# A change to a kernel

A Trainium2 kernel in raw Bass. Each change is traced through the code before it is run; then its result is given, and at the end why.

## The inputs

From the reference program:

~~~python
D_MODEL = 1024
BATCH = 1
SEQ = 2048
DEPTH = 1
D_MIX = D_MODEL
DN_WIDTH = D_MIX // 2
DN_HEADS = 4
DN_HEAD_DIM = DN_WIDTH // DN_HEADS
DN_CONV = 4
DN_CHUNK = 64
CF_WIDTH = D_MIX - DN_WIDTH
CF_KERNEL = 31
IN_COLS = 4 * DN_WIDTH + 2 * DN_HEADS + 2 * CF_WIDTH
N_GROUPS = 8
EXPERTS_PER_GROUP = 8
N_EXPERTS = N_GROUPS * EXPERTS_PER_GROUP
TOP_K = 2
D_EXPERT = D_MODEL // 2
MOE_BLOCK = 128
EPS = 1e-6
N_MOD = 6
kernel_name = "hybrid_deltanet_conformer_hmoe_block"
F32 = jnp.float32
_drawn_inputs = setup_inputs
def setup_inputs(seed: int = 0) -> dict:
    key = jax.random.key(seed)
    ks = jax.random.split(key, 32)
    L, D = DEPTH, D_MODEL
    nrm = lambda k, shape, s: jax.random.normal(k, shape, F32) * s
    gain = lambda k, shape: 1.0 + 0.02 * jax.random.normal(k, shape, F32)
    dt = jnp.exp(jax.random.uniform(ks[7], (L, DN_HEADS), F32) * (math.log(0.1) - math.log(1e-3)) + math.log(1e-3))
    return {
        "x": nrm(ks[0], (BATCH, SEQ, D), 1.0),
        "c": nrm(ks[1], (BATCH, D), 1.0),
        "w_ada": nrm(ks[2], (L, D, N_MOD * D), 0.5 * D ** -0.5),
        "b_ada": nrm(ks[3], (L, N_MOD * D), 0.02),
        "norm_pre_mix": gain(ks[4], (L, D)),
        "norm_post_mix": gain(ks[5], (L, D)),
        "w_in": nrm(ks[6], (L, D, IN_COLS), D ** -0.5),
        "dn_conv_w": nrm(ks[8], (L, DN_CONV, 3 * DN_WIDTH), DN_CONV ** -0.5),
        "dn_a_log": jnp.log(jax.random.uniform(ks[9], (L, DN_HEADS), F32, 1.0, 16.0)),
        "dn_dt_bias": dt + jnp.log(-jnp.expm1(-dt)),
        "dn_norm_w": gain(ks[10], (L, DN_HEAD_DIM)),
        "cf_pw1_b": nrm(ks[11], (L, 2 * CF_WIDTH), 0.02),
        "cf_dw_w": nrm(ks[12], (L, CF_KERNEL, CF_WIDTH), CF_KERNEL ** -0.5),
        "cf_dw_b": nrm(ks[13], (L, CF_WIDTH), 0.02),
        "cf_ln_w": gain(ks[14], (L, CF_WIDTH)),
        "cf_ln_b": nrm(ks[15], (L, CF_WIDTH), 0.02),
        "w_out": nrm(ks[16], (L, D_MIX, D), D_MIX ** -0.5),
        "norm_pre_ffn": gain(ks[17], (L, D)),
        "norm_post_ffn": gain(ks[18], (L, D)),
        "w_router_group": nrm(ks[19], (L, D, N_GROUPS), D ** -0.5),
        "b_router_group": nrm(ks[20], (L, N_GROUPS), 0.01),
        "w_router_expert": nrm(ks[21], (L, D, N_EXPERTS), D ** -0.5),
        "b_router_expert": nrm(ks[22], (L, N_EXPERTS), 0.01),
        "w_gate": nrm(ks[23], (L, N_EXPERTS, D, D_EXPERT), D ** -0.5),
        "w_up": nrm(ks[24], (L, N_EXPERTS, D, D_EXPERT), D ** -0.5),
        "w_down": nrm(ks[25], (L, N_EXPERTS, D_EXPERT, D), D_EXPERT ** -0.5),
    }
def setup_inputs(seed=0):
    import zlib
    import numpy as np
    out = dict(_drawn_inputs(seed))
    spreads = {}
    factors = {'cf_ln_b': 2.693, 'norm_post_ffn': 8.0, 'b_router_expert': 2.887}
    for name, (base, spread) in spreads.items():
        noise = np.random.default_rng([zlib.crc32(name.encode()), seed]).standard_normal(out[name].shape)
        drawn = base * np.exp(spread * noise) if base else spread * noise
        out[name] = __import__('jax').numpy.asarray(drawn.astype(out[name].dtype))
    for name, factor in factors.items():
        out[name] = (out[name] * factor).astype(out[name].dtype)
    return out
~~~

## The kernel

This version passes the check below. Parts that the changes do not touch are left out, as marked.

~~~python
import itertools
from contextlib import ExitStack
import numpy as np
import concourse.bass as bass
from concourse import mybir
from concourse.alu_op_type import AluOpType as ALU
P = 128
SEQ, D = 2048, 1024
NCH = SEQ // P
KD = D // P
HEADS, HD = 4, 128
DNW = HEADS * HD
# ... lines 13 to 23 left out
DE = 512
KE = DE // P
EPS = 1e-6
ROOT_D = float(D) ** 0.5
HB = P // 2
PAIRS = NE // 2
GROUPS, EACH = 11, 4
FULL = 9
LONG, SHORT = 2 * GROUPS, EACH * GROUPS
POS = LONG + SHORT
SHORTS = [j for j in range(SHORT) if j < EACH * FULL or j % EACH != EACH - 1]
QB = P // 4
STEPS = 2 * SEQ // HB + GROUPS + len(SHORTS) - GROUPS
I_START = POS
I_SHORT = I_START + LONG + 1
I_STEP = I_SHORT + SHORT
I_COLS = I_STEP + STEPS + 1
# ... lines 41 to 43 left out
ADA = 6 * D // 512
ADA_FIRST = 4
ADA_EARLY = ADA - 2
PT = 32
# ... lines 48 to 53 stand in the diff
SLOT = 3 * KD * DE
FORCED = float(1 << 18)
FIRST_RANK, LAST_RANK = GROUPS, NE - 1
F32, BF16, I32, U32 = mybir.dt.float32, mybir.dt.bfloat16, mybir.dt.int32, mybir.dt.uint32
# ... lines 58 to 64 left out
CH_LNW, CH_LNB = CH_DWB + CFG, CH_DWB + 2 * CFG
CH_COLS = CH_DWB + 3 * CFG
C_ID, C_UI, C_US, C_LS, C_ONE, C_LV = 0, 1, 2, 3, 4, 5
# ... lines 68 to 80 left out
    seen, at = {}, {}
    for h, half in BLOCKS:
        way = (side_at(src, h, half), side_at(dst, h, half))
        at[h, half] = (way[0], seen.get(way, 0))
# ... lines 85 to 94 left out
def build_mixer(nc, t, r, dram):
    sems = []
    with ExitStack() as own:
        def sb(name, shape, dt=F32):
            return own.enter_context(nc.sbuf_tensor(name, shape, dt))
        def sem(name):
            sems.append(nc.alloc_semaphore(name))
            return sems[-1]
# ... lines 103 to 114 left out
        x1 = sb("x1", [P, D])
# ... lines 116 to 154 left out
        def ps(name, shape):
            return own.enter_context(nc.psum_tensor(name, shape, F32))
# ... lines 157 to 168 left out
        (x_loaded, x_ss, x_var, x_rstd, xn_ready, xnT_ps, hT_ready) = map(sem, (
            "x_loaded", "x_ss", "x_var", "x_rstd", "xn_ready", "xnT_ps", "hT_ready"))
        (cfa_ps, cfb_ps, q_ps, k_ps, v_ps, z_ps) = map(sem, (
            "cfa_ps", "cfb_ps", "q_ps", "k_ps", "v_ps", "z_ps"))
        (cfa_evac, cfb_evac, q_evac, k_evac, v_evac, z_evac) = map(sem, (
            "cfa_evac", "cfb_evac", "q_evac", "k_evac", "v_evac", "z_evac"))
        halo_dn, halo_cf, glu_done, cf_tap, dn_tap, z_ready = map(sem, (
            "halo_dn", "halo_cf", "glu_done", "cf_tap", "dn_tap", "z_ready"))
        (ba_biased, ba_neg, ba_exp, ba_ln, beta_den, softplus, g_ready, gU_ready, dec_ps, gates_ps,
         dec_exp, gates_exp, EU_masked, EU_ready) = map(sem, (
            "ba_biased", "ba_neg", "ba_exp", "ba_ln", "beta_den", "softplus", "g_ready", "gU_ready",
            "dec_ps", "gates_ps", "dec_exp", "gates_exp", "EU_masked", "EU_ready"))
        (qkv_act, qk_sq, kr_ps, vr_ps, ssq_ps, ssn_ready, ssk_ready, ssk_eps, k_copied, kdec_ready,
         k_scale, sqk_ready, vs_ready, kk_ps, attn_ps, KT_ready, attnT_ready) = map(sem, (
            "qkv_act", "qk_sq", "k_rows_ps", "v_rows_ps", "ssq_ps", "ssn_ready", "ssk_ready", "ssk_eps",
            "k_copied", "kdec_ready", "k_scale", "sqk_ready", "vs_ready", "kk_ps", "attn_ps", "KT_ready", "attnT_ready"))
        (strict_ready, g0_ready, v0_ready, d0_ps, d0_ready, el_ps, v_ready, dn_ready, p6_ps, p6_ready, n6_ps,
         m_ready) = map(sem, (
            "strict_ready", "g0_ready_", "v0_ready", "d0_ps", "d0_ready", "elimination_ps", "v_ready_", "dn_ready",
            "p6_ps", "p6_ready", "n6_ps", "m_ready"))
        (kS_ps, eS_ready, x_ready, oS_ps, vn_ps, vn_ready, oa_ps, dS_ps, S_decayed, S_ready, o_step, o_ss, o_rs,
         o_gated, oT_ps, oT_ready) = map(sem, (
            "kS_ps", "eS_ready", "xv_ready", "oS_ps", "vn_ps", "vn_ready", "oa_ps", "dS_ps", "S_decayed", "S_ready",
            "o_step", "o_ss", "o_rs", "o_gated", "oT_ps", "oT_ready"))
        csum_half, csum_ready, vsum_half, vsum_ready = map(sem, (
            "channel_sum_half", "channel_sum", "square_sum_half", "square_sum"))
        (mean_ps, xc_ready, xc_sq, var_ps, lnr_var, lnr_ready, lnd_ready, lnr_ps, cfn_ready, cf_ready) = map(sem, (
            "mean_ps", "xc_ready", "xc_sq", "var_ps", "lnr_var", "lnr_ready", "lnd_ready", "lnr_ps", "cfn_ready",
            "cf_ready"))
        (xr_loaded, mix_ps, mix_ss, mix_var, mix_rstd, mix_normed, x1_ready, x1_ss, x1_var, x1_rstd,
         h2n_ready, x1_out, h2n_out, h2T_ps, h2T_ready, lg_ps, lg_ready, lg_out, o_den, consts_set) = map(sem, (
            "xr_loaded", "mix_ps", "mix_ss", "mix_var", "mix_rstd", "mix_normed", "x1_ready", "x1_ss",
            "x1_var", "x1_rstd", "h2n_ready", "x1_out", "h2n_out", "h2T_ps", "h2T_ready", "lg_ps",
            "lg_ready", "lg_out", "o_den", "consts_set"))
        inverse_step = sem("inverse_step")
        choice_step, early_in = sem("choice_step"), sem("early_logits_in")
        params_in, rows_in, late_in, bias_in, vector_once, tensor_once, scalar_once = map(sem, (
            "params_in", "rows_in", "late_params_in", "bias_in", "vector_once", "tensor_once", "scalar_once"))
        ONCE = {name: (signal, n + 1) for signal, names in (
            (vector_once, ("bias_cleared", "selc_set", "masks_placed", "masks_set", "adab_set", "params_set", "scale1_0", "scale1_1",
                           "scale2_0", "scale2_1", "early_tot", "picked", "first_ready", "h2T_late")),
            (tensor_once, ("adab_ps", "early_ps", "picked_ps")), (scalar_once, ("c_silu", "decay_exp")))
            for n, name in enumerate(names)}
        wa_in = [sem(f"w_ada_in{n}") for n in range(ADA_FIRST)]
        win_in = [sem(f"w_in_in{n}") for n in range(6)]
        wout_in = [sem("w_out_in0"), sem("w_out_in1")]
        ada_ps, part_read, sum_ps, sum_read, g2_out = map(sem, (
            "ada_ps", "ada_part_read", "ada_sum_ps", "ada_sum_read", "g2_out"))
        ident = t.cst[:, C_ID, :]
# ... lines 218 to 222 left out
        x1d = dram["x1"].rearrange("(n p) d -> n p d", p=P)
# ... lines 224 to 234 left out
        def _(sp):
# ... lines 236 to 238 left out
            def load_xr(i):
# ... lines 240 to 242 left out
                sp.dma_start(x1[:], chunk(xd, i)).then_inc(xr_loaded, 16)
            def stores(i):
                sp.wait_ge(x1_ready, i + 1)
                sp.dma_start(chunk(x1d, i), x1[:]).then_inc(x1_out, 16)
# ... lines 247 to 263 left out
            for n, (first, last) in enumerate(WIN_PARTS):
# ... lines 265 to 269 left out
                sp.dma_start(t.win[:, :, first:last], dram["w_in"][:, :, first:last]).then_inc(win_in[n], 16)
# ... lines 271 to 296 left out
            sp.dma_start(t.ids0, dram["ids"]).then_inc(early_in, 16)
# ... lines 298 to 310 left out
        def _(pe):
# ... lines 312 to 442 left out
            def first_transposes(i):
                pe.wait_ge(g0_ready, i + 1)
                pe.sem_inc(inverse_step, 1)
# ... lines 446 to 733 left out
        def _(act):
# ... lines 735 to 738 left out
            def front_hT(j, first=0, last=KD):
                act.wait_ge(xnT_ps, j + 1)
                act.wait_ge(z_ps, j)
                for k in range(first, last):
                    ins = act.activation(hT[:, k, :], pj[1 - k // 4][:, k % 4, :], ACT.Identity, bias=t.B1[:, k:k + 1],
                                         scale=t.A1[:, k:k + 1])
# ... lines 745 to 807 left out
            def ln_act(i, first=0, last=CFG, routed=None):
                act.wait_ge(cfn_ready, i + 1)
                act.wait_ge(lg_ps, i if routed is None else routed)
                for g in range(first, last):
                    ins = act.activation(mixT[:, HEADS + g, :], xc[:, g, :], ACT.Silu,
                                         bias=t.chp[:, CH_LNB + g:CH_LNB + g + 1],
                                         scale=t.chp[:, CH_LNW + g:CH_LNW + g + 1])
# ... lines 815 to 833 left out
            def last_p_evac(i):
                act.wait_ge(p6_ps, i + 1)
                act.wait_ge(n6_ps, i)
                act.activation(P6[rows(1), :, :], b5[rows(1), 0:2, :].rearrange("p a (b c) -> p (a b) c", b=2),
                               ACT.Copy, scale=-1.0).then_inc(p6_ready, 1)
# ... lines 839 to 850 left out
            def x1_squares(i):
                act.wait_ge(x1_ready, i + 1)
                act.activation(junk[:], x1[:], ACT.Square, accum_out=ss2).then_inc(x1_ss, 1)
            def h2(i, first=0, last=KD):
                act.wait_ge(h2T_ps, i + 1)
                for k in range(first, last):
                    ins = act.activation(mixT[:, k, :], wideT[:, k, :], ACT.Identity, bias=t.B2[:, k:k + 1],
                                         scale=t.A2[:, k:k + 1])
                if last == KD:
                    ins.then_inc(h2T_ready, 1)
            def h2_half(i):
                act.wait_ge(h2T_ps, i + 1)
                for k in range(KD // 2):
                    ins = act.activation(mixT[:, k, :], wideT[:, k, :], ACT.Identity, bias=t.B2[:, k:k + 1],
                                         scale=t.A2[:, k:k + 1])
                ins.then_inc(h2T_ready, 1)
            def h2_aside(i, first, last):
# ... lines 868 to 870 left out
                for k in range(first, last):
                    ins = act.activation(glut_zn[:, k, :], pj[k // 4][:, k % 4, :], ACT.Identity, bias=t.B2[:, k:k + 1],
                                         scale=t.A2[:, k:k + 1])
# ... lines 874 to 999 left out
            front_gates(0)
            front_hT(1)
            ada_evac(5)
            front_decays(0)
            turn(0, False, True, True)
            act.wait_ge(sum_read, ADA_EARLY)
            with act.Fori(1, NCH - 2) as i:
                turn(i, True, True, True)
            turn(NCH - 2, True, True, False)
            last_turn(NCH - 1)
        @block.gpsimd
        def _(pool):
            def rsqrt_row(src, mid, dst, after, var, done, j):
                pool.wait_ge(after, j + 1)
                pool.tensor_tensor(mid, src, eps_d, ALU.add).then_inc(var, 1)
                pool.wait_ge(var, j + 1)
# ... lines 1016 to 1076 left out
            def ln_rstd(i):
# ... lines 1078 to 1081 left out
                pool.tensor_tensor(lnd, ident, lnr[:].to_broadcast([P, P]), ALU.mult).then_inc(lnd_ready, 1)
# ... lines 1083 to 1148 left out
        def _(dve):
# ... lines 1150 to 1303 left out
            def h2(i):
# ... lines 1305 to 1400 left out
            def pick_first():
# ... lines 1402 to 1407 left out
                dve.tensor_scalar(first_at[0:NE, :], first_pick[0:NE, :], first_rank[0:NE, :], None, ALU.is_equal).then_inc(vector_once, 1)
            def place_first():
                dve.wait_ge(*ONCE["picked_ps"])
                dve.wait_ge(*ONCE["picked"])
                dve.tensor_copy(r.first[:], e_ids).then_inc(vector_once, 1)
# ... lines 1413 to 1453 left out
            LATE, FIRST_LATE, LAST_LATE = 27, 20, 30
# ... lines 1455 to 1457 left out
            dve.tensor_reduce(selc[:], ident[:, 0:P:PT], AXX, ALU.add).then_inc(vector_once, 1)
# ... lines 1459 to 1513 left out
def load_long(eng, r, dram, m, expert, u):
    dst = r.longdn[u][:] if m == 2 else r.longgu[u][:, m * KD:(m + 1) * KD, :]
    eng.dma_start(dst.rearrange("p k f -> p (k f)"), weights_of(dram, m, expert)).then_inc(r.long_in[m][u], 16)
# ... lines 1517 to 1523 left out
def routing_programs(r, t, dram):
    def sem(name):
        return t.ctx.enter_context(t.nc.semaphore(name))
# ... lines 1527 to 1543 left out
    ge, eq, ohg, sel, oh1, oh2, ew, gs, tot, W = c.ge, c.eq, c.ohg, c.sel, c.oh1, c.oh2, c.ew, c.gs, c.tot, c.W
# ... lines 1545 to 1556 left out
    dk2, rowf, stepf, idf = (in_slot(2, NCH) for _ in range(4))
# ... lines 1558 to 1566 left out
    step, shifted, gexp, need_e2, e2, m_ready, rank_ps, perm_ready, order_ps, diag_ready, base_ps = map(
        sem, ("route_step", "group_shifted", "group_exp", "gap_ready", "gap_exp", "choices_ready",
              "rank_ps", "perm_ready", "order_ps", "diag_ready", "base_ps"))
    where_ready, row_made, step_pool, step_dve, table_ps, rankers_set = map(sem, (
        "where_ready", "row_made", "step_made_pool", "step_made_dve", "table_ps", "rankers_set"))
    info_ready, ready = sem("info_ready"), sem("route_ready")
    begun_ready, short_ps = sem("begun_ready"), sem("short_ps")
    setup_set, counts_bf, sums_step, sums_ready = map(sem, ("setup_set", "counts_in_bf16", "sums_step", "sums_ready"))
# ... lines 1575 to 1581 left out
    away = in_slot(len(turns_act), STEPS + 2)
    negid = in_slot(2, NCH)
    step_away, step_act, negid_set = sem("steps_away_made"), sem("step_made_act"), sem("minus_id_set")
    def route_sync(sp):
        sp.wait_ge(info_ready, 1)
        short = short_expert(sp, r, 1)
        for m in range(3):
            sp.wait_ge(r.short_in[m], 16)
# ... lines 1590 to 1595 stand in the diff
        pool.memset(rank_at[:], -1.0)
        for row, (narrow, half, wide) in ((widths, (QB, HB, P - QB)), (recips, (128.0, 64.0, 128.0 / 3)), (least, (1.0, 1.0, 1.0)),
                                          (lane_of, (AT_WIDTH, 2 * AT_WIDTH, 3 * AT_WIDTH + AT_ROW))):
            long, short = in_groups(row)
            pool.memset(long[:, :, 0], float(wide))
            pool.memset(long[:, :, 1], float(half) + (2.0 * AT_ROW if row is lane_of else 0.0))
            pool.memset(short[:, :, 0], float(narrow))
            pool.memset(short[:, 0:FULL, 1:], float(half))
            pool.memset(short[:, FULL:, 1:EACH - 1], float(half))
            pool.memset(short[:, FULL:, EACH - 1], 0.0 if row is least else float(half))
# ... lines 1606 to 1608 left out
        pool.memset(lanes[:, FULL:, EACH - 1], -float(AT_STEP)).then_inc(setup_set, 1)
# ... lines 1610 to 1617 left out
        pool.memset(r.xg[:], 0.0).then_inc(r.cleared, 1)
# ... lines 1619 to 1625 left out
        pool.wait_ge(ready, 1)
        pool.wait_ge(r.cleared, 1)
        pool.indirect_dma_start(out=r.xg[:], out_offset=None, in_=dram["h2"],
                                in_offset=bass.IndirectOffsetOnAxis(ap=r.tok[:, 0:1], axis=0),
                                bounds_check=SEQ - 1, oob_is_err=False).then_inc(r.x_in, 16)
    def route_scalar(act):
# ... lines 1632 to 1637 left out
        for a, places in enumerate(ACT_AT):
            own_turns = [(a * len(places) + m, PIECE * a + n) for m, n in enumerate(places)]
            for m, n in own_turns:
                act.activation(away[:, m, :], srow[:], ACT.Abs, bias=stepf[:, n // NCH, n % NCH:n % NCH + 1],
                               scale=-1.0).then_inc(step_away, 1)
            for m, n in own_turns:
                act.wait_ge(step_away, m + 1)
                act.activation(stepoh[:, n, :], away[:, m, :], ACT.Relu, bias=idf[:, n // NCH, n % NCH:n % NCH + 1],
                               scale=negid[:, n // NCH, n % NCH:n % NCH + 1]).then_inc(step_act, 1)
    def route_tensor(pe):
# ... lines 1648 to 1657 left out
        for half in range(2):
# ... lines 1659 to 1664 left out
        pe.matmul(ip[0:1, POS:POS + STEPS + 1], begun[:], t.cst[:, C_ID, 0:STEPS + 1], start=True, stop=True).then_inc(short_ps, 1)
# ... lines 1666 to 1669 left out
        for n in range(2 * NCH):
# ... lines 1671 to 1673 left out
            if n in turns_pool:
                pe.wait_ge(step_pool, turns_pool.index(n) + 1)
            elif n in turns_act:
                pe.wait_ge(step_act, turns_act.index(n) + 1)
            else:
                pe.wait_ge(step_dve, turns_dve.index(n) + 1)
# ... lines 1680 to 1683 left out
    def route_vector(dve):
        count = [0]
        def then(ins):
            count[0] += 1
            ins.then_inc(step, 1)
            dve.wait_ge(step, count[0])
# ... lines 1690 to 1712 left out
        dve.tensor_scalar(perm[0:NE, :], rank_at[0:NE, :], rankcol[0:NE, :], None,
                          ALU.is_equal).then_inc(perm_ready, 1)
        dve.wait_ge(order_ps, 1)
        dve.wait_ge(perm_ready, 1)
        dve.tensor_copy(r.info[0:1, 0:POS], ip[0:1, 0:POS]).then_inc(info_ready, 1)
# ... lines 1718 to 1741 left out
        dve.tensor_copy(r.info[0:1, I_START:I_SHORT], starts[0:1, :]).then_inc(info_ready, 1)
        dve.tensor_copy(r.info[0:1, I_SHORT:I_STEP], from_one[0:1, LONG:]).then_inc(info_ready, 1)
# ... lines 1744 to 1748 left out
        dve.tensor_scalar(r.info[0:1, I_STEP:I_STEP + STEPS + 1], ip[0:1, POS:POS + STEPS + 1], -1.0, None, ALU.add).then_inc(info_ready, 1)
# ... lines 1750 to 1773 left out
        dve.scalar_tensor_tensor(rowf[:], done_rows, float(QB), ranki[:], ALU.mult, ALU.add).then_inc(where_ready, 1)
        dve.wait_ge(where_ready, 1)
        rows_of = rowf[:].rearrange("p k t -> p (k t)")
        def row_onehots(first):
            dve.tensor_tensor(rowoh[:, first:first + PIECE, :], over_heads(rowio[:], PIECE),
                              over_cols(rows_of[:, first:first + PIECE], P), ALU.is_equal).then_inc(row_made, 1)
# ... lines 1780 to 1783 left out
        for first in range(0, 2 * NCH, PIECE):
            row_onehots(first)
            for n in turns_dve:
                if first <= n < first + PIECE:
# ... lines 1788 to 1792 left out
        then(dve.reciprocal(r.wts[:, :, 0], gs))
        then(dve.tensor_tensor(r.wts[:, :, 1], r.wts[:, :, 0], ew, ALU.mult))
        dve.wait_ge(info_ready, 4)
        dve.wait_ge(table_ps, 1)
        then(dve.tensor_scalar(free[:], tb[:, 0:STEPS + 2], 0.0, float(FREE_ROW + 1), ALU.is_equal, ALU.mult))
        then(dve.scalar_tensor_tensor(r.ids[:].bitcast(I32), tb[:, 0:STEPS + 2], -1.0, free[:], ALU.add, ALU.add))
# ... lines 1799 to 1807 stand in the diff
            return own.enter_context(nc.sbuf_tensor(name, shape, dt))
        def sem(name):
            return t.ctx.enter_context(nc.semaphore(name))
        xg, xT = r.xg, t.scratch[:, 0:D].rearrange("p (k c) -> p k c", k=KD)
        y, hs = t.scratch[:, D:2 * D], t.scratch[:, 2 * D:2 * D + DE]
        hT = t.scratch[:, 2 * D + DE:2 * D + 2 * DE].rearrange("p (k c) -> p k c", k=KE)
        gcol, scol = r.gcol, sb("scatter_rows", [P, 1], U32)
        gu_ps, x_ps, y_ps = (own.enter_context(nc.psum_tensor(n, [P, 2, DE], F32)) for n in ("gate_up_ps", "xT_ps", "y_ps"))
# ... lines 1816 to 1818 left out
        hp = own.enter_context(nc.psum_tensor("hidT_ps", [P, KE, P], F32))
        yp = [y_ps[:, n, :] for n in range(2)]
        moe_ps = [gu_ps, x_ps, y_ps]
        cleared, gcol_set, x_in = r.cleared, r.gcol_set, r.x_in
        (scol_set, y_out, xT_ps, xT_ready, gate_done, up_done, silu_done, hid_ready,
         hidT_done, hidT_ready, y0_done, y1_done, y0_ready, y1_ready) = map(sem, (
            "scatter_rows_set", "y_out", "xT_done", "xT_ready", "gate_done",
            "up_done", "silu_done", "hid_ready", "hidT_done", "hidT_ready", "y0_done", "y1_done", "y0_ready",
# ... lines 1827 to 1832 stand in the diff
        junk2 = xT[:].rearrange("p k c -> p (k c)")
# ... lines 1834 to 1849 stand in the diff
        x1d = dram["x1"].rearrange("(n p) d -> p n d", p=P)
        od = dram["out"].rearrange("o (n p) d -> (o n) p d", p=P)
        ident = t.cst[:, C_ID, :]
        SIDES = ((slice(0, QB), (slice(QB, HB), slice(HB, HB + QB), slice(HB + QB, P))), (slice(0, HB), (slice(HB, P),)))
        def start_of(eng, a):
            return eng.value_load(r.info[0:1, bass.ds(a + I_START, 1)], min_val=0, max_val=STEPS)
        def end_of(eng, a):
# ... lines 1857 to 1863 stand in the diff
            route_sync(sp)
            freed = (gate_done, up_done, y1_done)
            def behind(n, following, next_short, v, a=None, u=None):
                end = sp.value_load(r.info[0:1, bass.ds(following + I_SHORT, 1)], min_val=1, max_val=STEPS)
                short = short_expert(sp, r, next_short)
                if a is not None:
                    last, long = end_of(sp, a), long_expert(sp, r, a + 2)
                for m in range(3):
                    sp.wait_ge(r.short_in[m], 16 * (n + 2))
                    sp.wait_ge(freed[m], end)
                    if a is not None:
                        sp.wait_ge(freed[m], last)
# ... lines 1876 to 1881 left out
            with sp.Fori(0, FULL - 1) as g:
# ... lines 1883 to 1886 left out
            for n in range(EACH * (FULL - 1), len(SHORTS) - 2):
                g, e = divmod(SHORTS[n], EACH)
                u = 0 if e == 0 else 1 if SHORTS[n + 1] // EACH > g else None
                if u is not None and 2 * g + u + 2 < LONG:
# ... lines 1891 to 1915 stand in the diff
            route_gpsimd(pool)
            info_known(pool)
            steps = steps_of(pool)
            def gather(s):
                pool.wait_ge(x_in, 16 * s)
                pool.wait_ge(xT_ps, 2 * s)
                pool.tensor_copy(gcol[:], r.tok[:, bass.ds(s, 1)]).then_inc(gcol_set, 1)
                pool.wait_ge(gcol_set, s)
                pool.wait_ge(cleared, 1)
                pool.indirect_dma_start(out=xg[:], out_offset=None, in_=dram["h2"],
                                        in_offset=bass.IndirectOffsetOnAxis(ap=gcol[:], axis=0),
                                        bounds_check=s + (SEQ - 1), oob_is_err=False).then_inc(x_in, 16)
            def scatter(s):
                pool.wait_ge(y_out, 16 * s)
                pool.tensor_copy(scol[:], r.ids[:, bass.ds(s, 1)]).then_inc(scol_set, 1)
                pool.wait_ge(scol_set, s + 1)
                pool.wait_ge(y0_ready, s + 1)
                pool.wait_ge(y1_ready, s + 1)
                pool.wait_ge(cleared, 1)
# ... lines 1935 to 1944 stand in the diff
            pool.wait_ge(y_out, 16 * steps)
            pool.wait_ge(hp_set, 1)
            for n in range(NCH):
                c = slice(n, n + 1)
# ... lines 1949 to 1951 left out
                pool.tensor_tensor(crs[:, c], cvar[:, c], hp2[:, 0:1], ALU.pow).then_inc(rs_done, 1)
        @block.tensor
        def _(pe):
            def x_transposes(s, half):
                if half == 0:
                    pe.wait_ge(x_in, 16 * (s + 1))
# ... lines 1958 to 1961 left out
                mm.then_inc(xT_ps, 1)
# ... lines 1963 to 2002 left out
            with pe.Fori(0, LONG // 2) as i:
                for u in range(2):
                    first, end = start_of(pe, 2 * i + u), end_of(pe, 2 * i + u)
# ... lines 2006 to 2016 left out
                        down(s, u, v, 0)
                        down(s, u, v, 1)
            for n in range(BUSY_LAST):
# ... lines 2020 to 2032 stand in the diff
        def _(act):
            def x_evac(s):
                act.wait_ge(xT_ps, 2 * (s + 1))
                act.wait_ge(up_done, s)
                for k in range(KD):
                    ins = act.activation(xT[:, k, :], xp[k // 4][:, k % 4, :], ACT.Identity,
                                         bias=t.B2[:, k:k + 1], scale=t.A2[:, k:k + 1])
                ins.then_inc(xT_ready, 1)
            def x_evac_first():
                act.wait_ge(xT_ps, 1)
                for k in range(KD // 2):
                    ins = act.activation(xT[:, k, :], xp[0][:, k, :], ACT.Identity, bias=t.B2[:, k:k + 1], scale=t.A2[:, k:k + 1])
# ... lines 2045 to 2049 left out
            def hid_evac(s):
                act.wait_ge(hidT_done, s + 1)
                act.wait_ge(y1_done, s)
                for k in range(0, KE, 2):
                    act.copy(hT[:, k:k + 2, :], hp[:, k:k + 2, :]).then_inc(hidT_ready, 1)
            def steps_of_expert(i, u):
                with act.Fori(start_of(act, 2 * i + u), end_of(act, 2 * i + u)) as s:
# ... lines 2057 to 2059 left out
            route_scalar(act)
            info_known(act)
            x_evac_first()
            with act.Fori(0, LONG // 2) as i:
                for u in range(2):
                    steps_of_expert(i, u)
            for u in range(2):
                for m in range(3):
# ... lines 2068 to 2079 stand in the diff
                if n in ON_PE:
                    a = ON_PE.index(n)
                    act.wait_ge(moe, a + 1)
# ... lines 2083 to 2089 stand in the diff
                if n in ON_PE and a + 4 < len(ON_PE):
                    weigh(a + 4)
                if n + 2 in IN_ROWS:
                    weigh_row(IN_ROWS.index(n + 2))
        @block.vector
        def _(dve):
            route_vector(dve)
            dve.wait_ge(xT_ps, 2)
# ... lines 2098 to 2102 left out
            steps = steps_of(dve)
            with dve.Fori(0, steps) as s:
# ... lines 2105 to 2107 left out
                for half in range(2):
                    dve.wait_ge(y_done[half], s + 1)
                    dve.wait_ge(y_out, 16 * s)
                    dve.tensor_copy(y[:, half * 512:(half + 1) * 512], yp[half]).then_inc(y_ready[half], 1)
# ... lines 2112 to 2126 stand in the diff
                if n + 1 < NCH:
                    gate_moe(n + 1)
                if n + 2 in IN_ROWS:
# ... lines 2130 to 2137 stand in the diff
def row_tiles(scratch, *sizes):
    ends = list(itertools.accumulate(sizes))
    assert ends[-1] <= EARLY * NR
    return [scratch[:, end - n:end] for n, end in zip(sizes, ends)]
def choice_tiles(scratch):
    at = [0]
    def part(*shape):
        size = 1
        for n in shape:
# ... lines 2147 to 2157 left out
    c.ge, c.eq, c.ohg, c.sel, c.oh1, c.oh2, c.sel2 = (part(NCH, NG) for _ in range(7))
    c.gm, c.gs, c.m1, c.m2, c.ix, c.ew = (part(NCH) for _ in range(6))
    c.io8, c.tot, c.wts = part(2, NG), part(NE), part(NCH, 2)
    c.ids, c.tok = part(STEPS + 2), part(STEPS + 2)
# ... lines 2162 to 2168 left out
def choose_group(dve, then, c, at, shifted=None):
# ... lines 2170 to 2180 left out
def choose_experts(dve, then, c, at, gap_ready=None):
# ... lines 2182 to 2193 left out
def build(nc, dram):
    with ExitStack() as ctx:
        def sb(where, name, shape, dt=F32):
            return where.enter_context(nc.sbuf_tensor(name, shape, dt))
        t, r = Tiles(), Tiles()
        t.ctx, t.nc = ctx, nc
# ... lines 2200 to 2206 left out
        r.first = sb(ctx, "first_experts", [1, 2], I32)
        r.long_in = [[ctx.enter_context(nc.semaphore(f"long_{n}0"))] for n in ("gate", "up", "down")]
        r.short_in = [ctx.enter_context(nc.semaphore(f"short_{n}")) for n in ("gate", "up", "down")]
# ... lines 2210 to 2214 left out
        with ExitStack() as mix:
# ... lines 2216 to 2221 left out
            t.rbias = sb(mix, "rbias", [P, NR])
            t.wr = sb(mix, "wr", [P, KD, NR])
            t.win = t.home[:, 0:WIN_COLS].rearrange("p (k c) -> p k c", k=KD)
            t.wout = t.home[:, WIN_COLS:WIN_COLS + WOUT_COLS].rearrange("p (k c) -> p k c", k=KD)
# ... lines 2226 to 2232 stand in the diff
        with ExitStack() as wts:
            r.xg, r.gcol = sb(wts, "xg", [P, D]), sb(wts, "gather_rows", [P, 1], U32)
            r.slot1, r.G2 = sb(wts, "long1", [P, SLOT]), sb(wts, "G2", [P, D])
            r.longgu.append(r.slot1[:, 0:2 * KD * DE].rearrange("p (k f) -> p k f", f=DE))
            r.longdn.append(r.slot1[:, 2 * KD * DE:SLOT].rearrange("p (k f) -> p k f", f=D))
            build_experts_and_combine(nc, r, t, dram)
def _constants():
# ... lines 2240 to 2242 left out
    cst = np.stack(mats, axis=1).astype(np.float32)
# ... lines 2244 to 2249 left out
    tok = np.arange(NCH)[None, :] * P + np.arange(P)[:, None]
    ids = np.stack([2 * tok, 2 * tok + 1], axis=2).astype(np.int32)
    return {"cst": cst, "io8": io8, "iop": iop, "ids": ids, "rkc": rkc}
def kernel(**inputs):
# ... lines 2254 to 2273 left out
    arrays, dram = {}, {}
    for n, v in feeds.items():
        v = np.ascontiguousarray(v)
        arrays[f"in_{n}_dram"] = v
        dram[n] = nc.dram_tensor(f"in_{n}_dram", v.shape, mybir.dt.from_np(v.dtype), kind="ExternalInput").ap()
    for n, shape, dt in (("x1", (SEQ, D), F32), ("h2", (SEQ, D), F32), ("y", (2 * SEQ, D), F32),
                         ("lg", (NCH, P, NR), F32), ("g2", (1, D), F32), ("table", (P * (STEPS + 2), 1), U32)):
        dram[n] = nc.dram_tensor(f"{n}_dram", shape, dt, kind=SCRATCH).ap()
    dram["out"] = nc.dram_tensor("out_0_dram", (1, SEQ, D), F32, kind="ExternalOutput").ap()
# ... lines 2283 to 2285 left out
~~~

## The check

Each version is built for the chip and then run in the instruction-level simulator with its race detector on. The run must end, and the outputs must be finite and agree with the reference within bounds. A version can fail by a data race, a semaphore race, a deadlock, NaN or inf, wrong values, a read of memory that it has not written, or a refusal by the build. The simulator fills memory that was never written with NaN and refuses most reads of bytes that still belong to an earlier tile.

## Change 1, to the kernel above

~~~diff
--- before.py
+++ after.py
@@ -48,6 +48,7 @@
 RANK_BITS, STEP_BITS, WIDTH_BITS = 11, 7, 2
 AT_STEP, AT_WIDTH, AT_ROW = 1 << RANK_BITS, 1 << (RANK_BITS + STEP_BITS), 1 << (RANK_BITS + STEP_BITS + WIDTH_BITS)
 FREE_ROW = 1 << 14
+LATE = 4
 BUSY_TABLE, BUSY_FIRST, BUSY_ROWS, BUSY_LAST = 10, 7, 1, 10
 SCRATCH = "Internal"
 WIN_COLS, WOUT_COLS, LATE_COLS = KD * IN_COLS, KD * D, 2 * QKVG * P + KD * P
@@ -1590,6 +1591,7 @@
             load_short(sp, r, dram, m, short, 1)
         sp.wait_ge(info_ready, 4)
         sp.wait_ge(r.x_in, 16)
+        sp.wait_ge(ready, 2)
     def route_gpsimd(pool):
         pool.memset(starts[:, 0:1], 0.0)
         pool.memset(srow[:, 0:1], 0.0)
@@ -1799,9 +1801,17 @@
         dve.tensor_scalar(r.tok[:].bitcast(I32), r.ids[:].bitcast(I32), 1, None,
                           ALU.logical_shift_right).then_inc(ready, 1)
         dve.wait_ge(ready, 1)
+        in_last = t.c.eq.rearrange("p t g -> p (t g)")[:, 0:2 * LATE].rearrange("p (k t) -> p k t", k=2)
+        late_rows = slice(NCH - LATE, NCH)
+        dve.tensor_scalar(r.info[0:1, I_COLS:I_COLS + 1], starts[0:1, LONG:LONG + 1], -1.0, None, ALU.add)
+        then(dve.tensor_scalar(in_last, stepf[:, :, late_rows], 1.0, starts[:, LONG:LONG + 1], ALU.add, ALU.is_equal))
+        then(dve.scalar_tensor_tensor(in_last, rowf[:, :, late_rows], -float(FREE_ROW), in_last, ALU.add, ALU.mult))
+        dve.tensor_scalar(r.last_row[:].bitcast(I32), in_last, float(FREE_ROW), None, ALU.add).then_inc(ready, 1)
     def info_known(eng):
         eng.wait_ge(info_ready, 4)
-    return route_sync, route_gpsimd, route_scalar, route_tensor, route_vector, info_known
+    def last_rows_known(eng):
+        eng.wait_ge(ready, 2)
+    return route_sync, route_gpsimd, route_scalar, route_tensor, route_vector, info_known, last_rows_known
 def build_experts_and_combine(nc, r, t, dram):
     with ExitStack() as own:
         def sb(name, shape, dt=F32):
@@ -1827,6 +1837,7 @@
             "y1_ready"))
         y_done, y_ready = (y0_done, y1_done), (y0_ready, y1_ready)
         G2, hp2 = r.G2, sb("half_pow2", [P, 2])
+        r.last_row = sb("last_step_row", [P, 2, LATE], U32)
         css, cvar, crs = (sb(n, [P, NCH]) for n in ("css", "cvar", "crs"))
         diags = [[ap[:, n:n + P] for n in range(k, k + 2 * P, P)] for ap in (hs[:], hT[:].rearrange("p k c -> p (k c)"))
                  for k in (0, 2 * P)]
@@ -1834,16 +1845,20 @@
         spare = [r.longgu[1][:], r.longdn[1][:], r.shortgu[:, 1], r.shortdn[:, 1], r.shortgu[:, 0]]
         yy = [flat[:, n:n + 2 * D].rearrange("p (k d) -> p k d", k=2)
               for flat in (ap.rearrange("p k f -> p (k f)") for ap in spare) for n in range(0, flat.shape[1], 2 * D)]
-        npf = yy[-1][:, 0, :]
+        LATE_BLOCKS = list(range(NCH - LATE, NCH))
+        ORDER = LATE_BLOCKS + list(range(NCH - LATE))
+        y_landed = [48 if n in LATE_BLOCKS else 16 for n in range(NCH)]
         x1_homes = [ap.rearrange("p k f -> p (k f)").rearrange("p (n d) -> p n d", d=D)
                     for ap in (r.longgu[0][:], r.longdn[0][:], r.shortdn[:, 0])]
         x1 = [home[:, n, :] for home in x1_homes for n in range(home.shape[1])]
+        npf = x1[ORDER[-1]]
         g2_in, g2_scaled, hp_set, x1_in, diag_set, moe, ss_done, var_done, rs_done, scaled, added, stored = map(sem, (
             "g2_in", "g2_scaled", "half_pow_set", "x1_in", "diag_set", "moe_ready", "c_ss", "c_var", "c_rstd",
             "c_scaled", "c_added", "c_stored"))
         first_half = sem("first_xT_half")
         y_in = [sem(f"cy_in{n}") for n in range(NCH)]
         weighted, summed = sem("row_weighted"), sem("rows_summed")
+        y_kept, none_set = sem("last_step_kept"), sem("last_columns_set")
         IN_ROWS = [n for n in range(NCH) if n % 5 == 3]
         ON_PE = [n for n in range(NCH) if n not in IN_ROWS]
         yd = dram["y"].rearrange("(n p k) d -> n p k d", p=P, k=2)
@@ -1857,7 +1872,9 @@
             return eng.value_load(r.info[0:1, bass.ds(a + (I_START + 1), 1)], min_val=1, max_val=STEPS)
         def steps_of(eng):
             return eng.value_load(r.info[0:1, I_START + LONG:I_START + LONG + 1], min_val=LONG, max_val=STEPS)
-        route_sync, route_gpsimd, route_scalar, route_tensor, route_vector, info_known = routing_programs(r, t, dram)
+        def last_step(eng):
+            return eng.value_load(r.info[0:1, I_COLS:I_COLS + 1], min_val=LONG - 1, max_val=STEPS)
+        route_sync, route_gpsimd, route_scalar, route_tensor, route_vector, info_known, last_rows_known = routing_programs(r, t, dram)
         block = own.enter_context(nc.Block())
         @block.sync
         def _(sp):
@@ -1891,25 +1908,29 @@
                     behind(n, SHORTS[n + 1], SHORTS[n + 2], n % 2, 2 * g + u, u)
                 else:
                     behind(n, SHORTS[n + 1], SHORTS[n + 2], n % 2)
-            def load_x1(n, first):
-                sp.dma_start(x1_homes[n], x1d[:, first:first + x1_homes[n].shape[1], :]).then_inc(x1_in, 16)
+            def load_x1(n, first, many):
+                sp.dma_start(x1_homes[n][:, 0:many, :], x1d[:, first:first + many, :]).then_inc(x1_in, 16)
             sp.wait_ge(y1_done, end_of(sp, LONG - 2))
-            load_x1(0, 0)
-            load_x1(1, KD)
-            sp.wait_ge(y1_done, sp.value_load(r.info[0:1, I_SHORT + SHORTS[-1]:I_SHORT + SHORTS[-1] + 1], min_val=1, max_val=STEPS))
-            load_x1(2, KD + KE)
+            load_x1(0, 0, KD)
+            load_x1(1, KD, KE - 1)
             sp.dma_start(G2[:], dram["g2"].to_broadcast([P, D])).then_inc(g2_in, 16)
             sp.dma_start(npf, dram["rows"][:, R_NPF:R_NPF + D].to_broadcast([P, D])).then_inc(g2_in, 16)
+            sp.wait_ge(y1_done, sp.value_load(r.info[0:1, I_SHORT + SHORTS[-1]:I_SHORT + SHORTS[-1] + 1], min_val=1, max_val=STEPS))
+            load_x1(2, KD + KE, KE)
+            sp.wait_ge(y_out, 16 * last_step(sp))
+            for n in LATE_BLOCKS:
+                sp.dma_start(yy[n], yd[n]).then_inc(y_in[n], 16)
             for m in range(3):
                 sp.wait_ge(r.short_in[m], 16 * len(SHORTS))
             sp.wait_ge(y_out, 16 * steps_of(sp))
-            for n in range(NCH):
-                if n == NCH - 1:
+            for n in ORDER[LATE:]:
+                if n == ORDER[-1]:
                     sp.wait_ge(g2_scaled, 1)
+                    sp.dma_start(x1[n], x1d[:, n, :]).then_inc(x1_in, 16)
                 sp.dma_start(yy[n], yd[n]).then_inc(y_in[n], 16)
             for n in range(NCH):
                 sp.wait_ge(added, n + 1)
-                sp.dma_start(od[n], yy[n][:, 0, :]).then_inc(stored, 16)
+                sp.dma_start(od[ORDER[n]], yy[ORDER[n]][:, 0, :]).then_inc(stored, 16)
             sp.wait_ge(stored, 16 * NCH)
         @block.gpsimd
         def _(pool):
@@ -1935,10 +1956,41 @@
                 pool.indirect_dma_start(out=dram["y"], out_offset=bass.IndirectOffsetOnAxis(ap=scol[:], axis=0),
                                         in_=y[:], in_offset=None,
                                         bounds_check=s + (2 * SEQ - 1), oob_is_err=False).then_inc(y_out, 16)
+            def gather_none():
+                pool.wait_ge(x_in, 16 * (steps + 1))
+                pool.wait_ge(xT_ps, 2 * (steps + 1))
+                pool.tensor_copy(gcol[:], r.tok[:, bass.ds(steps + 1, 1)]).then_inc(none_set, 1)
+                pool.wait_ge(none_set, 1)
+                pool.indirect_dma_start(out=xg[:], out_offset=None, in_=dram["h2"],
+                                        in_offset=bass.IndirectOffsetOnAxis(ap=gcol[:], axis=0),
+                                        bounds_check=SEQ - 1, oob_is_err=False).then_inc(x_in, 16)
+            def scatter_last():
+                pool.wait_ge(y_out, 16 * last)
+                pool.wait_ge(y0_ready, steps)
+                pool.wait_ge(y1_ready, steps)
+                pool.tensor_copy(scol[:], r.ids[:, bass.ds(steps - 1, 1)]).then_inc(none_set, 1)
+                pool.wait_ge(none_set, 2)
+                pool.indirect_dma_start(out=dram["y"][0:2 * (SEQ - LATE * P)], out_offset=bass.IndirectOffsetOnAxis(ap=scol[:], axis=0),
+                                        in_=y[:], in_offset=None,
+                                        bounds_check=2 * (SEQ - LATE * P) - 1, oob_is_err=False).then_inc(y_out, 16)
+            def last_rows(n):
+                pool.wait_ge(y_in[n], 16)
+                for k in range(2):
+                    pool.indirect_dma_start(out=yy[n][:, k, :], out_offset=None, in_=dram["h2"],
+                                            in_offset=bass.IndirectOffsetOnAxis(
+                                                ap=r.last_row[:, k, n - LATE_BLOCKS[0]:n - LATE_BLOCKS[0] + 1], axis=0),
+                                            bounds_check=P - 1, oob_is_err=False).then_inc(y_in[n], 16)
             gather(1)
-            with pool.Fori(0, steps) as s:
+            last_rows_known(pool)
+            last = last_step(pool)
+            with pool.Fori(0, last) as s:
                 gather(s + 2)
                 scatter(s)
+            gather_none()
+            scatter_last()
+            pool.wait_ge(y_kept, 16)
+            for n in LATE_BLOCKS:
+                last_rows(n)
             pool.memset(hp2[:, 0:1], -0.5)
             pool.memset(hp2[:, 1:2], D * EPS).then_inc(hp_set, 1)
             pool.wait_ge(x_in, 16 * (steps + 2))
@@ -2020,13 +2072,14 @@
                 pe.matmul(hp[:].rearrange("p k c -> p (k c)"), ident, t.cst[:, C_UI:C_UI + 4, :], start=True, stop=True)
             pe.wait_ge(xT_ready, steps_of(pe) + 1)
             for a, n in enumerate(ON_PE):
+                at = ORDER[n]
                 pe.wait_ge(diag_set, 2 * (a + 1))
-                pe.wait_ge(y_in[n], 16)
+                pe.wait_ge(y_in[at], y_landed[at])
                 if a > 2:
                     pe.wait_ge(scaled, ON_PE[a - 3] + 1)
                 for half in range(2):
                     for k in range(2):
-                        mm = pe.matmul(moe_ps[a % 3][:, half, :], diags[a % 4][k], yy[n][:, k, half * 512:(half + 1) * 512],
+                        mm = pe.matmul(moe_ps[a % 3][:, half, :], diags[a % 4][k], yy[at][:, k, half * 512:(half + 1) * 512],
                                        start=(k == 0), stop=(k == 1))
                 mm.then_inc(moe, 1)
         @block.scalar
@@ -2068,12 +2121,17 @@
                     act.wait_ge(r.long_in[m][u], 16 * (LONG // 2))
             def weigh(a):
                 for k in range(2):
-                    act.activation(diags[a % 4][k], ident, ACT.Identity, scale=r.wts[:, ON_PE[a], k:k + 1]).then_inc(diag_set, 1)
+                    act.activation(diags[a % 4][k], ident, ACT.Identity, scale=r.wts[:, ORDER[ON_PE[a]], k:k + 1]).then_inc(diag_set, 1)
             def weigh_row(b):
-                n = IN_ROWS[b]
-                act.wait_ge(y_in[n], 16)
+                n = ORDER[IN_ROWS[b]]
+                act.wait_ge(y_in[n], y_landed[n])
                 act.activation(yy[n][:, 0, :], yy[n][:, 0, :], ACT.Identity, scale=r.wts[:, n, 0:1]).then_inc(weighted, 1)
-            act.wait_ge(y1_done, steps_of(act))
+            steps = steps_of(act)
+            act.wait_ge(x_in, 16 * (steps + 2))
+            act.wait_ge(y0_ready, steps)
+            act.wait_ge(y1_ready, steps)
+            act.dma_start(dram["h2"][0:P], y[:]).then_inc(y_kept, 16)
+            act.wait_ge(y1_done, steps)
             for a in range(4):
                 weigh(a)
             for n in range(NCH):
@@ -2083,7 +2141,7 @@
                     total = moe_ps[a % 3][:].rearrange("p k c -> p (k c)")
                 else:
                     act.wait_ge(summed, IN_ROWS.index(n) + 1)
-                    total = yy[n][:, 0, :]
+                    total = yy[ORDER[n]][:, 0, :]
                 if n > 0:
                     act.wait_ge(ss_done, n)
                 act.activation(junk2, total, ACT.Square, accum_out=css[:, n:n + 1]).then_inc(ss_done, 1)
@@ -2112,15 +2170,15 @@
             dve.wait_ge(g2_in, 32)
             dve.scalar_tensor_tensor(G2[:], G2[:], ROOT_D, npf, ALU.mult, ALU.mult).then_inc(g2_scaled, 1)
             def sum_rows(b):
-                n = IN_ROWS[b]
+                n = ORDER[IN_ROWS[b]]
                 dve.wait_ge(weighted, b + 1)
-                dve.wait_ge(y_in[n], 16)
+                dve.wait_ge(y_in[n], y_landed[n])
                 dve.scalar_tensor_tensor(yy[n][:, 0, :], yy[n][:, 1, :], r.wts[:, n, 1:2], yy[n][:, 0, :], ALU.mult,
                                          ALU.add).then_inc(summed, 1)
             def gate_moe(n):
                 dve.wait_ge(ss_done, n + 1)
-                total = moe_ps[ON_PE.index(n) % 3][:].rearrange("p k c -> p (k c)") if n in ON_PE else yy[n][:, 0, :]
-                dve.tensor_tensor(yy[n][:, 1, :], total, G2[:], ALU.mult).then_inc(scaled, 1)
+                total = moe_ps[ON_PE.index(n) % 3][:].rearrange("p k c -> p (k c)") if n in ON_PE else yy[ORDER[n]][:, 0, :]
+                dve.tensor_tensor(yy[ORDER[n]][:, 1, :], total, G2[:], ALU.mult).then_inc(scaled, 1)
             dve.wait_ge(g2_scaled, 1)
             gate_moe(0)
             for n in range(NCH):
@@ -2130,8 +2188,9 @@
                     sum_rows(IN_ROWS.index(n + 2))
                 dve.wait_ge(scaled, n + 1)
                 dve.wait_ge(rs_done, n + 1)
-                dve.wait_ge(x1_in, 48)
-                dve.scalar_tensor_tensor(yy[n][:, 0, :], yy[n][:, 1, :], crs[:, n:n + 1], x1[n], ALU.mult,
+                dve.wait_ge(x1_in, 48 if n < NCH - 1 else 64)
+                out = yy[ORDER[n]]
+                dve.scalar_tensor_tensor(out[:, 0, :], out[:, 1, :], crs[:, n:n + 1], x1[ORDER[n]], ALU.mult,
                                          ALU.add).then_inc(added, 1)
 class Tiles:
     pass
@@ -2226,7 +2285,7 @@
             t.late = t.home[:, WIN_COLS + WOUT_COLS:].rearrange("p (g c) -> p g c", c=P)
             build_mixer(nc, t, r, dram)
         r.ids, r.tok, r.wts = t.c.ids.bitcast(U32), t.c.tok.bitcast(U32), t.c.wts
-        r.info = sb(ctx, "info", [1, I_COLS], I32)
+        r.info = sb(ctx, "info", [1, I_COLS + 1], I32)
         for n, signals in zip(("gate", "up", "down"), r.long_in):
             signals.append(ctx.enter_context(nc.semaphore(f"long_{n}1")))
         r.cleared, r.gcol_set, r.x_in = (ctx.enter_context(nc.semaphore(n)) for n in ("xg_cleared", "gather_rows_set", "x_in"))
~~~

### Trace

1. Hunks in order.
- Constants: `LATE = 4`.
- `route_sync`: one more wait, `ready` 2.
- `route_vector`: writes `info[I_COLS]`, a temporary in `t.c.eq`, and `r.last_row`; `ready` goes to 2. New `last_rows_known`.
- Tiles: `r.last_row` [P,2,4], `ORDER`, `y_landed`, `npf` moved from `yy[-1]` to `x1[ORDER[-1]]`; semaphores `y_kept`, `none_set`.
- Sync: x1 loads split, late blocks loaded early, a fourth `x1_in` load, stores in `ORDER`.
- Pool: loop shortened by one; `gather_none`, `scatter_last`, `last_rows`.
- Tensor, scalar, vector: `ORDER` indexing, `y_landed` waits, a scalar-queue DMA of `y` to `h2[0:P]`, and `x1_in` waits of 48 or 64.
- `r.info` grows by one column.

2. Does the routing tail compute the right rows? `stepf + 1 == starts[LONG]` marks step `steps-1`, the 0-based numbering that `scatter(s)` uses on `r.ids[:, s]`. Then `(rowf - 16384) * mark + 16384` gives the row (0..127), or 16384, which is above `bounds_check=P - 1`. Shapes are [P,2,4] throughout. The dependent operations are separated by `then`. The `info` write has no increment of its own, but later vector instructions of the strict FIFO engine end with the `ready` increment. Column `I_COLS` exists because the tile has `I_COLS + 1` columns. The allocation behind `rowf` and `stepf` is left out; the new `sp.wait_ge(ready, 2)` keeps loads issued after `route_sync` behind the last reads of them.

3. Do the gather counts still agree? The first gather (token column 0) and `gather(1)` make 32. The loop `0..last-1` runs `gather(2)` to `gather(steps)`, which makes `16*(steps+1)`. `gather_none` waits for that value, takes column `steps+1` (at most `STEPS+1`, within `STEPS+2`), and brings `x_in` to `16*(steps+2)`, the old total. `gcol` is rewritten only after the previous gather landed, and `none_set` 1 precedes its use.

4. Could the shorter loop hang? `gather_none` waits for `xT_ps` at `2*(steps+1)`, the same value that the old `gather(steps+1)` needed, and again before the last scatter. The scalar engine reaches its new waits after its expert loops, so it owes no evacuation then. `y0_ready` and `y1_ready` at `steps` come from the vector loop, whose `y_out` wait of at most `16*(steps-1)` is met by the loop's scatters. No cycle appears.

5. Does `scatter_last` collide with the early loads? It waits for `16*last`, then writes only `dram["y"][0:3072]`. The early loads read `yd[12..15]`, rows 3072 to 4095, after `y_out` at `16*last`. The ranges are disjoint and the earlier scatters have landed. Sync cannot pass that wait on the last scatter's increments alone, because `scatter_last` is issued behind the same value.

6. Are the late homes free? `yy[12..15]` is `shortgu[:, 0]`. There are 42 entries in `SHORTS`; by the alternation `n % 2` the final one, index 41, is in slot 1, and index 40 in slot 0. Sync has waited for `y1_done` at the start of the final short, so slot 0 is done with. `x1_homes[2]`, `shortdn[:, 0]`, is behind the same wait.

7. Is `h2[0:P]` free when the scalar queue writes `y` there? Its wait `x_in` at `16*(steps+2)` covers every gather. Later readers in `last_rows` wait for `y_kept` 16. After the vector loop's last copies into it, `y` is only read by this DMA and by `scatter_last`.

8. Late `y` rows belonging to the last step are never scattered, so the early load can copy unwritten DRAM into `yy[n]`. The two gathers of `last_rows(n)` then replace exactly those rows, and consumers wait for `y_in` at 48, the full total of three DMAs. Pool waits for 16 before issuing the second and third, so that intermediate value is unambiguous. Whether a plain copy of NaN fill is itself objected to is not shown by the printed lines; it remains a secondary risk.

9. `npf` is `x1[11]`, the fourth block of `longdn[0]`. `load_x1(1, KD, KE - 1)` fills blocks 8, 9, 10 and leaves it alone. The `g2_in` wait of 32 covers both loads, and block 11 is overwritten with x1 only after `g2_scaled` 1. The bytes are correctly handed over.

10. Is the count on `x1_in` sound? Four DMAs now increment it:
- homes 0 (8 blocks): +16
- home 1 (3 blocks): +16
- home 2 (4 blocks): +16
- `sp.dma_start(x1[n], x1d[:, n, :]).then_inc(x1_in, 16)` for block 11: +16

The vector engine waits `48 if n < NCH - 1 else 64`. At n = 15 the total is 64, which is complete. At n = 0, `ORDER[0]` = 12, so `x1[12]` from home 2 is read after 48.

11. Can 48 be met without home 2? Before the fourth load sync waits for `y_out`, `short_in` and `g2_scaled`. None of these waits for `x1_in`. `g2_scaled` depends on `g2_in`, fed by DMAs issued before home 2's load, so it says nothing about home 2. Thus homes 0 and 1 (32) plus block 11 (16) give 48 while home 2 is still in flight. The Trainium skill's DMA page states that completion is not FIFO per issuing engine, and that when DMAs in flight share one semaphore a wait can be filled by a later DMA's engine completions.

12. Does the vector engine's own progress hold the fourth load back? It publishes `g2_scaled` before `gate_moe(0)` and before any `x1_in` wait. The fourth load is issued during the `ORDER[LATE:]` loads, with no wait on `added`. It is therefore concurrent with the waits for n = 0 to 14, and different sets of increments can satisfy them. Before the change exactly three DMAs existed and 48 was the full total, so this ambiguity is new. The kernel elsewhere splits partial waits across semaphores (`win_in[n]`, `y_in[n]`) or lets the earlier increments land before issuing more.

13. Remaining places. PE, `weigh`, `weigh_row`, `sum_rows` and `gate_moe` all map through `ORDER`, while `css` and `crs` remain indexed by position n. Output uses `od[ORDER[n]]` after `added` at `n + 1`. PE's `scaled` wait still uses positions. These agree.

14. Weighing: the routing, gathers, scatter split and buffer hand-overs close. The `x1_in` wait at 48 with an unordered fourth incrementing DMA does not, and the ambiguity exists on every run whatever the actual timing. The dependent x1 read might also be a data race, but its cause is the semaphore. The copied unwritten rows rank below it as a possibility. The expected failure is a semaphore race on `x1_in`.

Verdict before the run: it fails with a semaphore race (chance of passing: 25 in 100).

### Result

The version produced NaN or inf.

~~~text
NonfiniteError: y_dram has 4096 nan elements, 1.5625%
~~~

## Trying a fix

Step 8's secondary risk is the fault: 4096 elements are four 1024-wide rows of one early `yd[n]` load, 1.5625% of 128 x 2 x 1024. Late `y_dram` rows need finite placeholders before any scatter. Step 11's unordered `x1_in` increment needs a wait at 48 too.

~~~diff
--- before.py
+++ after.py
@@ -1879,4 +1879,7 @@
         @block.sync
         def _(sp):
+            for n in LATE_BLOCKS:
+                for k in range(2):
+                    sp.dma_start(yd[n][:, k, :], x1d[:, 0, :]).then_inc(y_kept, 16)
             route_sync(sp)
             freed = (gate_done, up_done, y1_done)
@@ -1927,4 +1930,5 @@
                 if n == ORDER[-1]:
                     sp.wait_ge(g2_scaled, 1)
+                    sp.wait_ge(x1_in, 48)
                     sp.dma_start(x1[n], x1d[:, n, :]).then_inc(x1_in, 16)
                 sp.dma_start(yy[n], yd[n]).then_inc(y_in[n], 16)
@@ -1984,4 +1988,5 @@
             last_rows_known(pool)
             last = last_step(pool)
+            pool.wait_ge(y_kept, 16 * 2 * LATE)
             with pool.Fori(0, last) as s:
                 gather(s + 2)
@@ -1989,5 +1994,5 @@
             gather_none()
             scatter_last()
-            pool.wait_ge(y_kept, 16)
+            pool.wait_ge(y_kept, 16 * (2 * LATE + 1))
             for n in LATE_BLOCKS:
                 last_rows(n)
~~~

Eight DMAs put finite `x1` rows into the late part of `y`; the pool waits for all 128 before the first scatter, and `last_rows` still replaces the missing rows. The scalar increment on `y_kept` follows that wait through `x_in`, so 128 is unambiguous, and 144 is the full total. The wait at 48 orders the fourth `x1_in` increment. The new risk is a DRAM to DRAM copy, and the left-out end of the mixer must have settled `x1`, which is likely. Chance of passing: 77 in 100.

The patched version stopped with an error in the simulator.

~~~text
RuntimeError: Attempt to update semaphore #151 cy_in12 in software dma but it must start at 0 and instead its value is 16
~~~

### A second try, on top of the first

The first fault is gone: no NaN is reported, and the pool reached `last_rows(12)`. A fault that it hid now shows. `cy_in12` is `y_in[12]`. Sync's load of `yy[12]` raises it to 16, `pool.wait_ge(y_in[n], 16)` demands that value, and then the pool's indirect gather, a software DMA, increments the same semaphore, which must start at 0. The changed `then_inc(y_in[n], 16)` in `last_rows` sets it off, for blocks 12 to 15 alike. The gathers need semaphores used by pool DMAs alone. The three consumers then have to wait for 32 on those. This also covers the plain load, because both gathers are issued after its 16 was seen. `x_in` and `y_out` show only pool DMAs, so no printed place repeats the slip.

~~~diff
--- before.py
+++ after.py
@@ -1848,5 +1848,4 @@
         LATE_BLOCKS = list(range(NCH - LATE, NCH))
         ORDER = LATE_BLOCKS + list(range(NCH - LATE))
-        y_landed = [48 if n in LATE_BLOCKS else 16 for n in range(NCH)]
         x1_homes = [ap.rearrange("p k f -> p (k f)").rearrange("p (n d) -> p n d", d=D)
                     for ap in (r.longgu[0][:], r.longdn[0][:], r.shortdn[:, 0])]
@@ -1858,4 +1857,6 @@
         first_half = sem("first_xT_half")
         y_in = [sem(f"cy_in{n}") for n in range(NCH)]
+        rows_in = [sem(f"last_rows_in{n}") for n in LATE_BLOCKS]
+        y_landed = [(rows_in[n - LATE_BLOCKS[0]], 32) if n in LATE_BLOCKS else (y_in[n], 16) for n in range(NCH)]
         weighted, summed = sem("row_weighted"), sem("rows_summed")
         y_kept, none_set = sem("last_step_kept"), sem("last_columns_set")
@@ -1984,5 +1985,5 @@
                                             in_offset=bass.IndirectOffsetOnAxis(
                                                 ap=r.last_row[:, k, n - LATE_BLOCKS[0]:n - LATE_BLOCKS[0] + 1], axis=0),
-                                            bounds_check=P - 1, oob_is_err=False).then_inc(y_in[n], 16)
+                                            bounds_check=P - 1, oob_is_err=False).then_inc(rows_in[n - LATE_BLOCKS[0]], 16)
             gather(1)
             last_rows_known(pool)
@@ -2080,5 +2081,5 @@
                 at = ORDER[n]
                 pe.wait_ge(diag_set, 2 * (a + 1))
-                pe.wait_ge(y_in[at], y_landed[at])
+                pe.wait_ge(*y_landed[at])
                 if a > 2:
                     pe.wait_ge(scaled, ON_PE[a - 3] + 1)
@@ -2130,5 +2131,5 @@
             def weigh_row(b):
                 n = ORDER[IN_ROWS[b]]
-                act.wait_ge(y_in[n], y_landed[n])
+                act.wait_ge(*y_landed[n])
                 act.activation(yy[n][:, 0, :], yy[n][:, 0, :], ACT.Identity, scale=r.wts[:, n, 0:1]).then_inc(weighted, 1)
             steps = steps_of(act)
@@ -2178,5 +2179,5 @@
                 n = ORDER[IN_ROWS[b]]
                 dve.wait_ge(weighted, b + 1)
-                dve.wait_ge(y_in[n], y_landed[n])
+                dve.wait_ge(*y_landed[n])
                 dve.scalar_tensor_tensor(yy[n][:, 0, :], yy[n][:, 1, :], r.wts[:, n, 1:2], yy[n][:, 0, :], ALU.mult,
                                          ALU.add).then_inc(summed, 1)
~~~

Each of the four new semaphores starts at 0 and gets two pool increments, so 32 is its full count and no consumer waits for a partial one. The pool's wait for 16 carries the plain load's order to them. The four extra semaphores should fit, with `cy_in12` at number 151 of the 256 on the core, of which some are reserved. What remains is a fault in the combine that no run has reached, such as a wrong row or an unordered buffer. Chance of passing: 83 in 100.

The patched version passed the check.

The run confirms that the placeholders and the pool-only `rows_in` semaphores pass the check; the patched version was not run on a chip. The patch cures the fault for the check and keeps the early loads, at the price of eight extra placeholder DMAs, which the first scatter now waits for. As for the first try's "needs a wait at 48 too": by the DMA page's ordering, home 2 has landed before the vector engine's first wait on `x1_in`, so on a chip the added wait is not needed for the result.

## Why change 1 failed

The rule is the task's check: memory never written holds NaN, and a read of memory that the version has not written fails. Before the change every load from `yd` came after `y_out` at `16 * steps_of(sp)`, when all rows were written. By the code a chip is not harmed: consumers waited for 48, after both gathers.

The second fault was in the change as well. The Trainium skill's DMA page asks for a dedicated semaphore that is 0 at its first DMA use, and the simulator enforces this for a software DMA. Before the change only sync's loads raised `y_in[n]`, and no pool DMA used it.

On a chip. Only the checker objects to this; by the code and the pages no harm to the result on a chip follows (not run).

The trace in hindsight. Step 8 set the real cause aside as "not shown by the printed lines", but the check's text does show it. Step 14 should have ranked it first. Step 8 also found pool's wait for 16 unambiguous, which is right for the count, but did not ask whether the first software DMA on a semaphore may find it raised to 16 by sync's load.

No run reported the race on `x1_in` that the verdict named, and the runs with the fourth load held back by a wait do not test it. If all 16 of block 11's increments had landed, the Trainium skill's DMA page says that each is strongly ordered after earlier writes of its engine, so home 2 would have landed too, against step 11's sum. By count a mixed case, eight engines with four increments and eight with two, also makes 48.

Steps 11, 12 and 14 missed what the vector engine waits for first. `gate_moe(0)` needs `ss_done`, which needs PE's wait for `y_in[12]` at 48, and that load was issued from the same queue behind home 2. By the same ordering all of home 2 has landed before the first `x1_in` wait, so on a chip no read of `x1` comes before its data.

To carry over. When a change loads a DRAM block before its last writer and patches the missing rows afterwards, check who wrote every byte of the early load; a later overwrite does not stop a checker that rejects unwritten memory when it is read. Check too that the first software DMA on a semaphore finds it at 0, not raised by a DMA from another queue.
